# Sharing of the expert value rows between the Vector engine and the matmul path, widened from the last chunks to all later chunks, with the tile-finish wait adapted

A Trainium2 kernel in raw Bass, reviewed for correctness before it was run.

## The reference

~~~python
import jax, jax.numpy as jnp
from jax import lax
import numpy as np
import math
D_MODEL = 1024
BATCH = 1
SEQ = 512
DEPTH = 1
N_META = 16
POOL_WIDTH = D_MODEL // 2
POOL_WINDOWS = (2, 4, 8, 16)
POOL_GROUP = POOL_WIDTH // len(POOL_WINDOWS)
N_HEADS = 8
HEAD_DIM = 64
ATTN_WIDTH = N_HEADS * HEAD_DIM
Q_BLOCK = 128
RMS_EPS = 1e-6
IN_SIZES = (POOL_WIDTH, POOL_WIDTH, ATTN_WIDTH, ATTN_WIDTH, ATTN_WIDTH, ATTN_WIDTH, N_HEADS, D_MODEL, D_MODEL)
N_IN = 2 * POOL_WIDTH + 4 * ATTN_WIDTH + N_HEADS + 2 * D_MODEL
def _split_points():
    pts, acc = [], 0
    for s in IN_SIZES[:-1]:
        acc += s
        pts.append(acc)
    return pts
def rmsnorm(x, g):
    xf = x.astype(jnp.float32)
    xf = xf * lax.rsqrt(jnp.mean(xf * xf, axis=-1, keepdims=True) + RMS_EPS)
    return (xf * g.astype(jnp.float32)).astype(x.dtype)
def causal_multiscale_pool(u, pool_w, pool_scale):
    B, L, _ = u.shape
    groups = jnp.split(u, len(POOL_WINDOWS), axis=-1)
    pos = jnp.arange(L, dtype=jnp.float32)[:, None]
    pooled = []
    for w, ug in zip(POOL_WINDOWS, groups):
        uf = ug.astype(jnp.float32)
        c = jnp.cumsum(uf, axis=1)
        c_prev = jnp.pad(c, ((0, 0), (w, 0), (0, 0)))[:, :L]
        count = jnp.minimum(pos + 1.0, float(w))
        pooled.append((c - c_prev) / count - uf)
    p = jnp.stack(pooled, axis=2).astype(u.dtype)
    y = jnp.einsum('blgc,gcd->blgd', p, pool_w)
    return y.reshape(B, L, POOL_WIDTH) * pool_scale
def forgetting_attention(q, k, v, log_f):
    B, L, H, Dh = q.shape
    pad = (Q_BLOCK - L % Q_BLOCK) % Q_BLOCK
    padw = ((0, 0), (pad, 0), (0, 0), (0, 0))
    qp, kp, vp = jnp.pad(q, padw), jnp.pad(k, padw), jnp.pad(v, padw)
    c = jnp.cumsum(log_f, axis=1)
    c = jnp.transpose(jnp.pad(c, ((0, 0), (pad, 0), (0, 0))), (0, 2, 1))
    Lp = L + pad
    scale = 1.0 / np.sqrt(HEAD_DIM)
    outs = []
    for i in range(Lp // Q_BLOCK):
        q0, q1 = i * Q_BLOCK, (i + 1) * Q_BLOCK
        qb, kb, vb = qp[:, q0:q1], kp[:, :q1], vp[:, :q1]
        s = jnp.einsum('bqhd,bkhd->bhqk', qb, kb).astype(jnp.float32) * scale
        s = s + c[:, :, q0:q1, None] - c[:, :, None, :q1]
        q_idx = jnp.arange(q0, q1)[:, None]
        k_idx = jnp.arange(q1)[None, :]
        valid = (k_idx <= q_idx) & ((k_idx >= pad) | (k_idx == q_idx))
        s = jnp.where(valid, s, -jnp.inf)
        p = jax.nn.softmax(s, axis=-1)
        outs.append(jnp.einsum('bhqk,bkhd->bqhd', p.astype(vb.dtype), vb))
    o = jnp.concatenate(outs, axis=1)[:, pad:]
    return o
def hybrid_layer(x, norm_g, w_in, b_forget, pool_w, pool_scale, w_up_pool, w_up_attn, w_out):
    B, L, _ = x.shape
    h = rmsnorm(x, norm_g)
    proj = jnp.einsum('bld,dn->bln', h, w_in)
    u_pool, z_pool, q, k, v, z_attn, f_logit, g_pool, g_attn = jnp.split(proj, _split_points(), axis=-1)
    y_pool = causal_multiscale_pool(u_pool, pool_w, pool_scale) * jax.nn.silu(z_pool)
    q = q.reshape(B, L, N_HEADS, HEAD_DIM)
    k = k.reshape(B, L, N_HEADS, HEAD_DIM)
    v = v.reshape(B, L, N_HEADS, HEAD_DIM)
    log_f = jax.nn.log_sigmoid((f_logit + b_forget).astype(jnp.float32))
    y_attn = forgetting_attention(q, k, v, log_f).reshape(B, L, ATTN_WIDTH) * jax.nn.silu(z_attn)
    merged = (jax.nn.sigmoid(g_pool) * jnp.einsum('blc,cd->bld', y_pool, w_up_pool)
              + jax.nn.sigmoid(g_attn) * jnp.einsum('blc,cd->bld', y_attn, w_up_attn))
    return x + jnp.einsum('bld,de->ble', merged, w_out)
def first_inputs(seed: int = 0) -> dict:
    key = jax.random.key(seed)
    ks = jax.random.split(key, 12)
    f0 = sum(IN_SIZES[:6])
    x = jax.random.normal(ks[0], (BATCH, SEQ, D_MODEL), jnp.float32)
    meta_tokens = jax.random.normal(ks[1], (N_META, D_MODEL), jnp.float32)
    norm_g = 1.0 + 0.02 * jax.random.normal(ks[2], (DEPTH, D_MODEL), jnp.float32)
    w_in = jax.random.normal(ks[3], (DEPTH, D_MODEL, N_IN), jnp.float32) * D_MODEL ** -0.5
    w_in = w_in.at[:, :, f0:f0 + N_HEADS].multiply(0.1)
    b_forget = (jnp.linspace(1.0, 6.0, N_HEADS, dtype=jnp.float32)[None, :]
                + 0.1 * jax.random.normal(ks[4], (DEPTH, N_HEADS), jnp.float32))
    pool_w = jax.random.normal(ks[5], (DEPTH, len(POOL_WINDOWS), POOL_GROUP, POOL_GROUP), jnp.float32) * POOL_GROUP ** -0.5
    pool_scale = 1.0 + 0.1 * jax.random.normal(ks[6], (DEPTH, POOL_WIDTH), jnp.float32)
    w_up_pool = jax.random.normal(ks[7], (DEPTH, POOL_WIDTH, D_MODEL), jnp.float32) * POOL_WIDTH ** -0.5
    w_up_attn = jax.random.normal(ks[8], (DEPTH, ATTN_WIDTH, D_MODEL), jnp.float32) * ATTN_WIDTH ** -0.5
    w_out = jax.random.normal(ks[9], (DEPTH, D_MODEL, D_MODEL), jnp.float32) * D_MODEL ** -0.5
    final_norm_g = 1.0 + 0.02 * jax.random.normal(ks[10], (D_MODEL,), jnp.float32)
    return {"x": x, "meta_tokens": meta_tokens, "norm_g": norm_g, "w_in": w_in,
            "b_forget": b_forget, "pool_w": pool_w, "pool_scale": pool_scale,
            "w_up_pool": w_up_pool, "w_up_attn": w_up_attn, "w_out": w_out,
            "final_norm_g": final_norm_g}
def first_block(x, meta_tokens, norm_g, w_in, b_forget, pool_w, pool_scale, w_up_pool, w_up_attn, w_out, final_norm_g):
    B = x.shape[0]
    meta = jnp.broadcast_to(meta_tokens.astype(x.dtype)[None], (B, N_META, D_MODEL))
    h = jnp.concatenate([meta, x], axis=1)
    for l in range(DEPTH):
        h = hybrid_layer(h, norm_g[l], w_in[l], b_forget[l], pool_w[l], pool_scale[l],
                         w_up_pool[l], w_up_attn[l], w_out[l])
    h = rmsnorm(h, final_norm_g)
    return h[:, N_META:]
CHUNK = 64
TOKEN_BLOCK = 128
EPS = 1e-6
SB_HEADS = 8
SB_HEAD_DIM = 64
SB_WIDTH = SB_HEADS * SB_HEAD_DIM
MLA_HEADS = 8
MLA_NOPE_DIM = 64
MLA_ROPE_DIM = 32
MLA_QK_DIM = MLA_NOPE_DIM + MLA_ROPE_DIM
MLA_V_DIM = 64
MLA_Q_RANK = 384
MLA_KV_RANK = 256
MLA_WIDTH = MLA_HEADS * MLA_V_DIM
ROPE_THETA = 10000.0
MIX_WIDTH = SB_WIDTH + MLA_WIDTH
IN_SPLITS = (SB_WIDTH, 2 * SB_WIDTH, 3 * SB_WIDTH,
             3 * SB_WIDTH + MLA_Q_RANK,
             3 * SB_WIDTH + MLA_Q_RANK + MLA_KV_RANK)
IN_PROJ_WIDTH = 3 * SB_WIDTH + MLA_Q_RANK + MLA_KV_RANK + MLA_ROPE_DIM
PEER_HEADS = 8
PEER_N_KEYS = 128
PEER_N_EXPERTS = PEER_N_KEYS * PEER_N_KEYS
PEER_KEY_DIM = 256
PEER_HALF_DIM = PEER_KEY_DIM // 2
PEER_TOPK = 16
def rms_norm(x, g):
    xf = x.astype(jnp.float32)
    y = xf * lax.rsqrt(jnp.mean(xf * xf, axis=-1, keepdims=True) + EPS)
    return (y * g.astype(jnp.float32)).astype(x.dtype)
def rope(x, pos):
    r = x.shape[-1]
    half = r // 2
    inv_freq = 1.0 / (ROPE_THETA ** (jnp.arange(half, dtype=jnp.float32) * (2.0 / r)))
    ang = pos.astype(jnp.float32)[..., None] * inv_freq
    cos = jnp.cos(ang)[:, :, None, :]
    sin = jnp.sin(ang)[:, :, None, :]
    xf = x.astype(jnp.float32)
    x1, x2 = xf[..., :half], xf[..., half:]
    out = jnp.concatenate([x1 * cos - x2 * sin, x1 * sin + x2 * cos], axis=-1)
    return out.astype(x.dtype)
def to_query_blocks(q):
    b, s, h, d = q.shape
    return q.reshape(b, s // Q_BLOCK, Q_BLOCK, h, d).transpose(1, 0, 3, 2, 4)
def from_query_blocks(o):
    nb, b, qb, h, d = o.shape
    return o.transpose(1, 0, 2, 3, 4).reshape(b, nb * qb, h * d)
def stick_breaking_attention(q, k, v):
    b, s, h, d = q.shape
    nb = s // Q_BLOCK
    scale = d ** -0.5
    kpos = jnp.arange(s)
    def block(args):
        qi, bi = args
        z = jnp.einsum('bhqd,bshd->bhqs', qi, k,
                       preferred_element_type=jnp.float32) * scale
        qpos = bi * Q_BLOCK + jnp.arange(Q_BLOCK)
        strict = kpos[None, :] < qpos[:, None]
        log_fail = jnp.where(strict, jax.nn.log_sigmoid(-z), 0.0)
        later = lax.cumsum(log_fail, axis=3, reverse=True) - log_fail
        a = jnp.where(strict, jnp.exp(jax.nn.log_sigmoid(z) + later), 0.0)
        return jnp.einsum('bhqs,bshd->bqhd', a.astype(v.dtype), v)
    out = lax.map(block, (to_query_blocks(q), jnp.arange(nb)))
    return from_query_blocks(out)
def chunk_causal_softmax_attention(q, k, v):
    b, s, h, dq = q.shape
    nb = s // Q_BLOCK
    scale = dq ** -0.5
    kchunk = jnp.arange(s) // CHUNK
    def block(args):
        qi, bi = args
        sc = jnp.einsum('bhqd,bshd->bhqs', qi, k,
                        preferred_element_type=jnp.float32) * scale
        qchunk = (bi * Q_BLOCK + jnp.arange(Q_BLOCK)) // CHUNK
        allowed = kchunk[None, :] <= qchunk[:, None]
        p = jax.nn.softmax(jnp.where(allowed, sc, -jnp.inf), axis=-1)
        return jnp.einsum('bhqs,bshd->bqhd', p.astype(v.dtype), v)
    out = lax.map(block, (to_query_blocks(q), jnp.arange(nb)))
    return from_query_blocks(out)
def peer_ffn(h, w_q, sub_keys, u, v):
    b, s, d = h.shape
    nb = (b * s) // TOKEN_BLOCK
    k = PEER_TOPK
    def block(xt):
        q = (xt @ w_q).reshape(TOKEN_BLOCK, PEER_HEADS, 2, PEER_HALF_DIM)
        sc = jnp.einsum('thcd,chnd->thcn', q, sub_keys,
                        preferred_element_type=jnp.float32)
        top_s, top_i = lax.top_k(sc, k)
        cand_s = top_s[:, :, 0, :, None] + top_s[:, :, 1, None, :]
        cand_i = top_i[:, :, 0, :, None] * PEER_N_KEYS + top_i[:, :, 1, None, :]
        best_s, best_pos = lax.top_k(cand_s.reshape(TOKEN_BLOCK, PEER_HEADS, k * k), k)
        idx = jnp.take_along_axis(cand_i.reshape(TOKEN_BLOCK, PEER_HEADS, k * k),
                                  best_pos, axis=-1)
        g = jax.nn.softmax(best_s, axis=-1)
        pre = jnp.einsum('td,thkd->thk', xt, u[idx], preferred_element_type=jnp.float32)
        coef = (g * jax.nn.gelu(pre, approximate=False)).astype(v.dtype)
        return jnp.einsum('thk,thkd->td', coef, v[idx])
    out = lax.map(block, h.reshape(nb, TOKEN_BLOCK, d))
    return out.reshape(b, s, d)
def second_inputs(seed: int = 0) -> dict:
    key = jax.random.key(seed)
    ks = jax.random.split(key, 20)
    f32 = jnp.float32
    def w(k_, shape, fan_in):
        return jax.random.normal(k_, shape, f32) * (fan_in ** -0.5)
    def gain(k_, shape):
        return 1.0 + 0.02 * jax.random.normal(k_, shape, f32)
    x = jax.random.normal(ks[0], (BATCH, SEQ, D_MODEL), f32)
    offset = jax.random.randint(ks[1], (BATCH, 1), 0, 1024, dtype=jnp.int32)
    positions = (offset + jnp.arange(SEQ, dtype=jnp.int32)[None, :]).astype(jnp.int32)
    return {
        "x": x,
        "positions": positions,
        "attn_norm": gain(ks[2], (DEPTH, D_MODEL)),
        "w_in": w(ks[3], (DEPTH, D_MODEL, IN_PROJ_WIDTH), D_MODEL),
        "cq_norm": gain(ks[4], (DEPTH, MLA_Q_RANK)),
        "w_uq": w(ks[5], (DEPTH, MLA_Q_RANK, MLA_HEADS * MLA_QK_DIM), MLA_Q_RANK),
        "ckv_norm": gain(ks[6], (DEPTH, MLA_KV_RANK)),
        "w_ukv": w(ks[7], (DEPTH, MLA_KV_RANK, MLA_HEADS * (MLA_NOPE_DIM + MLA_V_DIM)), MLA_KV_RANK),
        "q_norm": gain(ks[8], (DEPTH, MLA_QK_DIM)),
        "k_norm": gain(ks[9], (DEPTH, MLA_QK_DIM)),
        "sb_out_norm": gain(ks[10], (DEPTH, SB_WIDTH)),
        "mla_out_norm": gain(ks[11], (DEPTH, MLA_WIDTH)),
        "w_o": w(ks[12], (DEPTH, MIX_WIDTH, D_MODEL), MIX_WIDTH),
        "ffn_norm": gain(ks[13], (DEPTH, D_MODEL)),
        "peer_w_q": w(ks[14], (DEPTH, D_MODEL, PEER_HEADS * PEER_KEY_DIM), D_MODEL),
        "peer_sub_keys": w(ks[15], (DEPTH, 2, PEER_HEADS, PEER_N_KEYS, PEER_HALF_DIM), PEER_HALF_DIM),
        "peer_u": w(ks[16], (DEPTH, PEER_N_EXPERTS, D_MODEL), D_MODEL),
        "peer_v": w(ks[17], (DEPTH, PEER_N_EXPERTS, D_MODEL), D_MODEL),
    }
def second_block(x, positions, attn_norm, w_in, cq_norm, w_uq, ckv_norm, w_ukv, q_norm, k_norm,
              sb_out_norm, mla_out_norm, w_o, ffn_norm, peer_w_q, peer_sub_keys, peer_u, peer_v):
    b, s, _ = x.shape
    for l in range(DEPTH):
        h = rms_norm(x, attn_norm[l])
        proj = h @ w_in[l]
        sb_q, sb_k, sb_v, cq, ckv, k_pe = jnp.split(proj, IN_SPLITS, axis=-1)
        sb = stick_breaking_attention(sb_q.reshape(b, s, SB_HEADS, SB_HEAD_DIM),
                                      sb_k.reshape(b, s, SB_HEADS, SB_HEAD_DIM),
                                      sb_v.reshape(b, s, SB_HEADS, SB_HEAD_DIM))
        q = (rms_norm(cq, cq_norm[l]) @ w_uq[l]).reshape(b, s, MLA_HEADS, MLA_QK_DIM)
        kv = (rms_norm(ckv, ckv_norm[l]) @ w_ukv[l]).reshape(b, s, MLA_HEADS, MLA_NOPE_DIM + MLA_V_DIM)
        k_nope, v = kv[..., :MLA_NOPE_DIM], kv[..., MLA_NOPE_DIM:]
        k_rot = jnp.broadcast_to(k_pe[:, :, None, :], (b, s, MLA_HEADS, MLA_ROPE_DIM))
        k = jnp.concatenate([k_nope, k_rot], axis=-1)
        q = rms_norm(q, q_norm[l])
        k = rms_norm(k, k_norm[l])
        q = jnp.concatenate([q[..., :MLA_NOPE_DIM], rope(q[..., MLA_NOPE_DIM:], positions)], axis=-1)
        k = jnp.concatenate([k[..., :MLA_NOPE_DIM], rope(k[..., MLA_NOPE_DIM:], positions)], axis=-1)
        mla = chunk_causal_softmax_attention(q, k, v)
        mixed = jnp.concatenate([rms_norm(sb, sb_out_norm[l]),
                                 rms_norm(mla, mla_out_norm[l])], axis=-1)
        x = x + mixed @ w_o[l]
        x = x + peer_ffn(rms_norm(x, ffn_norm[l]), peer_w_q[l], peer_sub_keys[l],
                         peer_u[l], peer_v[l])
    return x
def setup_inputs(seed=0):
    out = dict(first_inputs(seed))
    for name, value in second_inputs(seed + 1).items():
        if name != "x":
            out[name + "_2"] = value
    return out
def reference(
    x, meta_tokens, norm_g, w_in, b_forget, pool_w, pool_scale, w_up_pool, w_up_attn, w_out,
    final_norm_g, positions_2, attn_norm_2, w_in_2, cq_norm_2, w_uq_2, ckv_norm_2, w_ukv_2,
    q_norm_2, k_norm_2, sb_out_norm_2, mla_out_norm_2, w_o_2, ffn_norm_2, peer_w_q_2,
    peer_sub_keys_2, peer_u_2, peer_v_2,
):
    x = first_block(
        x, meta_tokens, norm_g, w_in, b_forget, pool_w, pool_scale, w_up_pool, w_up_attn, w_out,
        final_norm_g,
    )
    return second_block(
        x, positions_2, attn_norm_2, w_in_2, cq_norm_2, w_uq_2, ckv_norm_2, w_ukv_2, q_norm_2,
        k_norm_2, sb_out_norm_2, mla_out_norm_2, w_o_2, ffn_norm_2, peer_w_q_2, peer_sub_keys_2,
        peer_u_2, peer_v_2,
    )
_drawn_inputs = setup_inputs
def setup_inputs(seed=0):
    import zlib
    import numpy as np
    out = dict(_drawn_inputs(seed))
    spreads = {}
    factors = {'norm_g': 5.179,
     'attn_norm_2': 2.85,
     'cq_norm_2': 5.763,
     'ckv_norm_2': 3.749,
     'q_norm_2': 5.486,
     'k_norm_2': 6.265,
     'sb_out_norm_2': 5.436,
     'mla_out_norm_2': 5.411,
     'ffn_norm_2': 8.0,
     'peer_w_q_2': 5.318,
     'peer_sub_keys_2': 5.292,
     'peer_u_2': 5.856,
     'peer_v_2': 5.298}
    for name, (base, spread) in spreads.items():
        noise = np.random.default_rng([zlib.crc32(name.encode()), seed]).standard_normal(out[name].shape)
        drawn = base * np.exp(spread * noise) if base else spread * noise
        out[name] = __import__('jax').numpy.asarray(drawn.astype(out[name].dtype))
    for name, factor in factors.items():
        out[name] = (out[name] * factor).astype(out[name].dtype)
    return out
~~~

## The kernel before

This version passed the check below.

Parts that the change does not touch are left out, as marked.

~~~python
from contextlib import ExitStack
import numpy as np
import concourse.bass as bass
from concourse import mybir
ALU = mybir.AluOpType
ACT = mybir.ActivationFunctionType
F32 = mybir.dt.float32
BF16 = mybir.dt.bfloat16
U32 = mybir.dt.uint32
I32 = mybir.dt.int32
AX = mybir.AxisListType.X
P = 128
D = 1024
T = 512
NT = T // P
META = 16
L = META + T
KC = D // P
H = 8
HD = 64
CH = T // P
EPS = 1e-6
NEG = -1e30
BELOW = -3e38
CQ, CKV, ROPE = 384, 256, 32
LAT = CQ + CKV + ROPE
QK = 96
NK = 128
TOPK = 16
INV_FREQ = 1.0 / (np.float32(10000.0) ** (np.arange(ROPE // 2, dtype=np.float32) * np.float32(2.0 / ROPE)))
TWO_PI = 2 * np.pi
# ... lines 32 to 34 left out
MAGIC = 1.5 * 2**23
G = 2
TG = NT // G
W = TG * P
LG = META + W
SLOTS = 5
SW = 2048
EARLY_BUFS = 6
EARLY_CHUNKS = 16
LEAD = 3
LAG = 2
SHARED = 3
def build(nc, a, out):
    ctx = ExitStack()
    with ctx:
        def sb(name, shape, dt=F32):
            return ctx.enter_context(nc.sbuf_tensor("sb_" + name, shape, dt))
        def sem(name):
            return ctx.enter_context(nc.semaphore(name))
# ... lines 54 to 64 left out
        newton = sb("newton", [P, 2, 2 * H])
        pstat = sb("pstat", [P, 2, NT * H])
        negc = sb("negc", [H, L])
        freq = sb("freq", [P, ROPE // 2])
        trig = sb("trig", [P, 2, NT, ROPE // 2])
        angle = sb("angle", [P, 2, NT * ROPE // 2])
        posi = sb("posi", [P, NT], I32)
        posf = sb("posf", [P, NT])
        iota = sb("iota", [P, TOPK])
        utail = sb("utail", [P, CH, META])
        poolw = sb("poolw", [P, CH, P])
        f_w = sb("f_w", [P, KC, H])
        idx = sb("idx", [P, NT, H * TOPK], U32)
        soft = sb("soft", [P, NT, H * TOPK])
        coef = sb("coef", [P, NT, H * TOPK])
        wring = sb("wring", [P, SLOTS, SW])
        AW = nc.sbuf_bytes_remaining // 4 - 16
        arena = sb("arena", [P, AW])
        psum = ctx.enter_context(nc.psum_tensor("ps", [P, 8, 512], F32))
        def cut(at, *shape):
# ... lines 85 to 89 left out
            elif len(shape) == 3:
                v = v.rearrange("p (a b c) -> p a b c", a=shape[0], b=shape[1])
            return v
        at = 0
        x1 = cut(at, TG, D); at += TG * D
# ... lines 95 to 104 left out
        kT = cut(first_at, CH, L)
        vtok = cut(first_at + CH * L, NT, T)
        vmeta = cut(first_at + CH * L + NT * T, T)
        assert CH * L + NT * T + T <= at - first_at
        skT = cut(at, 2 * H, P); at += 2 * H * P
        sc = cut(at, 2 * H, P); at += 2 * H * P
# ... lines 111 to 130 left out
        PT = cut(gates_at + 2 * KC * W + 2 * L, 2, 5, P)
# ... lines 132 to 166 left out
        FIRST_KEYS = len(gathered)
        gathered += [cut(keys_at + n * D, D) for n in range((2 * (first_at - keys_at)) // D)]
        FIRST_LAYER = len(gathered)
        gathered += [cut(late_at + n * D, D) for n in range((layer_end - late_at) // D)]
        NB = len(gathered)
# ... lines 172 to 199 left out
        landed = [sem(f"gathered{i}") for i in range(NB)]
        u_used = sem("u_used"); v_used = sem("v_used"); vector_used = sem("vector_used"); gelu_done = sem("gelu_done")
        coef_done = sem("coef_done"); diag_done = sem("diag_done"); acc_done = sem("acc_done")
        acc_read = sem("acc_read"); out_sent = sem("out_sent")
# ... lines 204 to 212 left out
        def evac_count(tag):
            n = index[tag]
            by = plan[n][1]
            return evac_sem[by], sum(b == by for _, b in plan[:n + 1])
        def wait_evac(eng, tag):
            s, n = evac_count(tag)
# ... lines 219 to 221 left out
        def bank(tag):
            return psum[:, plan[index[tag]][0], :]
        def wait_bank(pe, tag):
            n = index[tag]
            before = [m for m in range(n) if plan[m][0] == plan[n][0]]
            if before:
                by = plan[before[-1]][1]
                pe.wait_ge(evac_sem[by], sum(b == by for _, b in plan[:before[-1] + 1]))
        GATES = [(s, c) for s in range(2) for c in range(KC // 2)]
        before_attention, dense_a, dense_v = {}, {}, {}
        for g in range(G):
# ... lines 233 to 290 left out
            if g == 0:
                for j in range(4):
                    ring(f"skT{j}", "A")
            dense_a[g] = sum(b == "A" for _, b in plan)
            dense_v[g] = sum(b == "V" for _, b in plan)
        PREP = [("xT", 0), ("xT", 1), ("q", 0), ("q", 1), ("s", 0), ("q", 2), ("s", 1), ("q", 3), ("s", 2), ("s", 3)]
        NP = len(PREP)
        PROJECT_AT = {2: (0, 1), 3: (2, 3)}
        PREP_AT = {5: (0, 1, 2), 6: (3, 4, 5), 7: (6, 7, 8)}
        w_in = a["w_in"][0]
        w_in2 = a["w_in_2"][0]
        def chunks(w):
            return w.rearrange("(c p) n -> p c n", p=P)
        U, Z, Q, K, V, ZA, F, G0, G1 = 0, 512, 1024, 1536, 2048, 2560, 3072, 3080, 4104
        units, where = [], {}
# ... lines 306 to 311 left out
        def dense(tag):
            return dense_done, index[tag] + 1
        for g in range(G):
            for name, c0, tag in (("zp", Z, f"zp{g}1"), ("u", U, "um" if g == 0 else f"u{g}1"),
# ... lines 316 to 322 left out
            weight(f"wup0{g}", chunks(a["w_up_pool"][0]), 2, dense(f"up1{g}3"))
            weight(f"wup1{g}", chunks(a["w_up_attn"][0]), 2, dense(f"up1{g}3"))
            weight(f"wout{g}", chunks(a["w_out"][0]), 2, dense(f"y{g}11"))
            weight(f"cqkv{g}", chunks(w_in2[:, 1536:2208]), 3, dense(f"ckv{g}1"))
            weight(f"sq{g}", chunks(w_in2[:, 0:512]), 4, dense(f"sq{g}1"))
            weight(f"uq{g}", chunks(a["w_uq_2"][0]), 2, dense(f"uq{g}11"))
            weight(f"ukv{g}", chunks(a["w_ukv_2"][0]), 2, dense(f"ukv{g}11"))
            weight(f"sk{g}", chunks(w_in2[:, 512:1024]), 4, dense(f"sk{g}1"))
            weight(f"sv{g}", chunks(w_in2[:, 1024:1536]), 4, dense(f"sv{g}1"))
            if g == 0:
                weight("subk", a["peer_sub_keys_2"][0].rearrange("c h n d -> n (c h) d"), 16, dense("skT3"))
            for t in range(TG * g, TG * g + TG):
                for kind in range(2):
                    weight(f"wo{kind}{t}", chunks(a["w_o_2"][0][512 * kind:512 * kind + 512]), 2,
                           (wo_done, 4 * t + 3 + kind))
                for j in range(4):
                    weight(f"pq{j}{t}", chunks(a["peer_w_q_2"][0][:, 512 * j:512 * j + 512]), 4,
                           (prep_mm, NP * t + PREP.index(("q", j)) + 1))
        def slot(n):
            src = units[n][0]
            c, w = src.shape[1], src.shape[2]
            return wring[:, n % SLOTS, 0:c * w].rearrange("p (c w) -> p c w", c=c)
        def wk(name, k):
            n, k0 = [(n, k0) for n, k0, hi in where[name] if k0 <= k < hi][0]
            return slot(n)[:, k - k0, :]
        def wait_weight(pe, name, k):
            for n, k0, _ in where[name]:
                if k == k0:
                    pe.wait_ge(w_landed[n % SLOTS], 16 * (n // SLOTS + 1))
        ATT = [(i, h) for i in range(NT) for h in range(H)]
        NA = TG * H
        def wo_bank(i, n):
            return (7, 4, 5, 6)[n] if i % TG == TG - 1 else 7
        def scores_of(t):
            if t % TG == 0:
                return sc
            if t < TG:
                return x1.rearrange("p a b -> p (a b)").rearrange("p (a b) -> p a b", b=P)
            return wring[:, (len(units) - 5) % SLOTS, :].rearrange("p (a b) -> p a b", b=P)
        def prep_ps(t, n):
            return psum[:, (0, 2, 1, 3)[n % 4] if t % TG == TG - 1 else 7, :]
        def meta_ps(n, i):
            if i < NT - 1:
                return psum[0:META, 4 + n % 2, 3 * P:4 * P]
            return psum[0:META, 2 * (n % 2) + 1, P:2 * P]
        CHUNKS = NT * H
        SEQ = [("u", k) for k in range(EARLY_CHUNKS)] + [("v", k) for k in range(LEAD)]
        v_next = LEAD
        for m in range(EARLY_CHUNKS, CHUNKS):
            SEQ.append(("u", m))
            for _ in range(2):
                if v_next <= m - LAG:
                    SEQ.append(("v", v_next))
                    v_next += 1
        SEQ += [("v", k) for k in range(v_next, CHUNKS)]
        assert sorted(SEQ) == sorted((kind, k) for kind in "uv" for k in range(CHUNKS))
        GATHERS = len(SEQ) * TOPK
        LATE = EARLY_CHUNKS * TOPK
        place = {item: n * TOPK for n, item in enumerate(SEQ)}
        def on_vector(k, j):
            return k >= CHUNKS - SHARED and j % 2 == 1
        v_at, taken = {}, {False: 0, True: 0}
        for k in range(CHUNKS):
            for j in range(TOPK):
                v_at[k, j] = taken[on_vector(k, j)]
                taken[on_vector(k, j)] += 1
        def buf(n):
            return n % EARLY_BUFS if n < LATE else (n - LATE) % NB
        turns, count_of, had, seen = [], {}, {}, {}
        for n in range(GATHERS):
            b = buf(n)
            had[n] = seen.get(b)
            count_of[n] = 16 * (sum(x == b for x in turns) + 1)
            turns.append(b)
            seen[b] = n
        def gather_of(n):
            kind, k = SEQ[n // TOPK]
            return kind, k, n % TOPK
        block = ctx.enter_context(nc.Block())
        @block.sync
        def _(sp):
            for n, (src, _) in enumerate(units):
                if n >= SLOTS:
                    sp.wait_ge(*units[n - SLOTS][1])
                if n == 2:
                    sp.wait_ge(x_in, 16 * (TG + 1))
                sp.dma_start(slot(n), src).then_inc(w_landed[n % SLOTS], 16)
            sp.wait_ge(x2_sent, 16 * TG)
            sp.wait_ge(wo_done, 4 * NT)
            sp.wait_ge(prep_evac, NP * NT)
            for t in range(TG):
                sp.dma_start(x2r[:, t, :], out[0, t * P:(t + 1) * P, :]).then_inc(x2_back, 16)
            for t in range(NT):
                sp.wait_ge(acc_read, t + 1)
                sp.dma_start(out[0, t * P:(t + 1) * P, :], ostage[:]).then_inc(out_sent, 16)
            sp.wait_ge(out_sent, 16 * NT)
        @block.gpsimd
        def _(gp):
            count = [0]
            def link(ins):
                count[0] += 1
                ins.then_inc(pool_chain, 1)
                gp.wait_ge(pool_chain, count[0])
            nc.gpsimd.memset(ones[:], 1.0)
            nc.gpsimd.memset(eps[:], EPS)
            nc.gpsimd.memset(eye8[:], 0.0)
            nc.gpsimd.memset(masks[:], 0.0)
            for j in range(ROPE // 2):
                nc.gpsimd.memset(freq[:, j:j + 1], float(INV_FREQ[j]))
            nc.gpsimd.memset(identb[:], 0.0)
            link(nc.gpsimd.memset(ident[:], 0.0))
            for m in (ident, identb):
                nc.gpsimd.affine_select(out=m[:], in_=m[:], compare_op=ALU.not_equal, fill=1.0, base=0,
                                        pattern=[[-1, P]], channel_multiplier=1)
            nc.gpsimd.affine_select(out=eye8[:], in_=eye8[:], compare_op=ALU.not_equal, fill=1.0, base=0,
                                    pattern=[[-1, H]], channel_multiplier=1)
            for m in range(2):
                nc.gpsimd.affine_select(out=masks[:, m, :], in_=masks[:, m, :], compare_op=ALU.is_ge, fill=NEG,
                                        base=-m, pattern=[[-1, P]], channel_multiplier=1)
            nc.gpsimd.iota(iota[:], [[1, TOPK]], base=0, channel_multiplier=0,
                           allow_small_or_imprecise_dtypes=True)
            link(nc.gpsimd.memset(masks[0:64, 2, 64:P], NEG))
            gp.sem_inc(consts, 1)
            def column(at, n, src):
                gp.dma_start(gains[:, at:at + n], src.rearrange("(c p) -> p c", p=P),
                             allow_slow_non_contiguous=True).then_inc(small_in, 16)
            gp.dma_start(f_w[:], chunks(w_in[:, F:F + H]), allow_slow_non_contiguous=True).then_inc(small_in, 16)
            gp.dma_start(gains[0:H, 40:41], a["b_forget"].rearrange("a h -> h a"),
                         allow_slow_non_contiguous=True).then_inc(small_in, 16)
            gp.dma_start(poolw[:], a["pool_w"][0].rearrange("g c d -> c g d")).then_inc(small_in, 16)
            column(GP, 4, a["pool_scale"][0])
# ... lines 454 to 459 left out
            gp.dma_start(posi[:], a["positions_2"].rearrange("a (t p) -> p (a t)", p=P),
                         allow_slow_non_contiguous=True).then_inc(small_in, 16)
            gp.dma_start(qk_gain[:, 0, :], a["q_norm_2"][0].partition_broadcast(P)).then_inc(small_in, 16)
            gp.dma_start(qk_gain[:, 1, :], a["k_norm_2"][0].partition_broadcast(P)).then_inc(small_in, 16)
            for n in range(GATHERS):
                kind, k, j = gather_of(n)
                if kind == "u" and j == 0:
                    gp.wait_ge(idx_ready, k + 1)
                if n == LATE + FIRST_KEYS:
# ... lines 469 to 471 left out
                if n == LATE + FIRST_LAYER:
                    gp.wait_ge(wo_done, 4 * NT)
                    gp.wait_ge(x2_added, 4 * NT)
                    gp.wait_ge(prep_evac, NP * NT)
                if had[n] is not None:
                    was, wk_, wj = gather_of(had[n])
                    if was == "u":
                        gp.wait_ge(u_used, TOPK * wk_ + wj + 1)
                    else:
                        gp.wait_ge(vector_used if on_vector(wk_, wj) else v_used, v_at[wk_, wj] + 1)
                table = a["peer_u_2" if kind == "u" else "peer_v_2"][0]
                t, s = k // H, (k % H) * TOPK + j
# ... lines 484 to 486 left out
        SMALL = 16 * 13
        @block.scalar
        def _(act):
# ... lines 490 to 499 left out
            def root(dst, src, scale=1.0):
                link(nc.scalar.activation(dst, src, ACT.Ln, bias=eps[0:src.shape[0], :], scale=scale))
                return nc.scalar.activation(dst, dst, ACT.Exp, scale=-0.5)
            def load_x(g):
                for t in range(TG):
# ... lines 505 to 524 left out
            def first_dense(g):
# ... lines 526 to 533 left out
                def pair(dst, c):
                    return dst[:, 2 * c:2 * c + 2, :]
                def halves(tag):
                    return bank(tag).rearrange("p (a b) -> p a b", a=2)
                for c in range(2):
                    wait_group(act, f"zp{g}{c}")
# ... lines 540 to 712 left out
            def second_attention(g):
# ... lines 714 to 739 left out
                for p in range(first, end):
# ... lines 741 to 761 left out
                    nc.scalar.activation(Pb2[:, 0, 0:w], Pb2[:, 0, 0:w], ACT.Exp).then_inc(exp2_done[0], 1)
                    if p % 2 == 0 and p > first:
                        squares(p // 2 - 1)
                copy_pT2(end - 1, 0)
# ... lines 766 to 776 left out
                for n in range(NP):
                    if n == 3 and g + 1 < G:
                        first_norm(g + 1)
                    if n == 2 and g + 1 == G:
                        for k in range(TG * H):
                            exp_soft(k)
# ... lines 783 to 798 left out
            act.dma_start(gains[:, GN:GN + 8], a["norm_g"][0].rearrange("(c p) -> p c", p=P),
                          allow_slow_non_contiguous=True).then_inc(gain_in, 16)
            first_norm(0)
            for g in range(G):
# ... lines 803 to 807 left out
            def diagonals(k):
                t, c = divmod(k, H)
                act.wait_ge(coef_done, k + 1)
                for j in range(TOPK):
                    if on_vector(k, j):
                        continue
                    n, s = v_at[k, j], c * TOPK + j
# ... lines 815 to 818 left out
            k = TG * H
            for kind, m in SEQ[EARLY_CHUNKS:]:
                if kind == "v":
                    if m == CHUNKS - LAG:
                        exp_soft(CHUNKS - 1)
                        gelu(CHUNKS - 1, CHUNKS)
                    diagonals(m)
                else:
# ... lines 827 to 832 left out
        def _(dve):
# ... lines 834 to 843 left out
            def refine(r, total, n=1):
# ... lines 845 to 848 left out
                link(nc.vector.scalar_tensor_tensor(r, t1, 1.5, r, ALU.add, ALU.mult))
            routed = [0] * NT
            dense_over = [False]
            early_over = [False]
# ... lines 853 to 884 left out
                cols = slice(h * TOPK, (h + 1) * TOPK)
                nc.vector.tensor_tensor(soft[:, t, cols], best[:], best[:, 0:1].to_broadcast([P, TOPK]),
                                        ALU.subtract).then_inc(soft_in, 1)
                nc.vector.tensor_scalar(posab[:, 0, :], posn[:], 4, None, ALU.logical_shift_right)
                link(nc.vector.tensor_scalar(posab[:, 1, :], posn[:], TOPK - 1, None, ALU.bitwise_and))
                link(nc.vector.tensor_copy(posf2[:], posab[:]))
                yield
                for half in range(2):
                    last = nc.vector.tensor_tensor(onehot[:, half], posf2[:, half, :].unsqueeze(2)
                                                   .to_broadcast([P, TOPK, TOPK]),
                                                   iota[:].unsqueeze(1).to_broadcast([P, TOPK, TOPK]), ALU.is_equal)
                link(last)
                for half in range(2):
                    last = nc.vector.tensor_tensor(onehot[:, half], onehot[:, half], topif[:, half, :].unsqueeze(1)
                                                   .to_broadcast([P, TOPK, TOPK]), ALU.mult)
                link(last)
                yield
                link(nc.vector.tensor_reduce(idxf[:, 0:2, :].rearrange("p a b -> p (a b)"),
                                             onehot.rearrange("p a b c -> p (a b) c"), AX, ALU.add))
                link(nc.vector.scalar_tensor_tensor(idxf[:, 2, :], idxf[:, 0, :], float(NK), idxf[:, 1, :], ALU.mult,
                                                    ALU.add))
                nc.vector.tensor_copy(idx[:, t, cols], idxf[:, 2, :]).then_inc(idx_ready, 1)
                topped[0] += 1
                yield
            def dots(k):
                t, c = divmod(k, H)
                for j in range(TOPK):
                    n = place["u", k] + j
                    s = c * TOPK + j
                    dve.wait_ge(landed[buf(n)], count_of[n])
                    nc.vector.tensor_tensor_reduce(out=gathered[buf(n)][:], in0=gathered[buf(n)][:],
                                                   in1=xn[:, t % TG, :], scale=1.0, scalar=0.0, op0=ALU.mult,
                                                   op1=ALU.add, accum_out=coef[:, t, s:s + 1]).then_inc(u_used, 1)
                    yield
            def weigh(k):
                t, c = divmod(k, H)
                cols = slice(c * TOPK, (c + 1) * TOPK)
                dve.wait_ge(soft_exp, k + 1)
                link(nc.vector.reciprocal(pstat[:, 1, k:k + 1], pstat[:, 0, k:k + 1]))
                dve.wait_ge(gelu_done, k + 1)
                nc.vector.scalar_tensor_tensor(coef[:, t, cols], coef[:, t, cols], pstat[:, 1, k:k + 1],
                                               soft[:, t, cols], ALU.mult, ALU.mult).then_inc(coef_done, 1)
            def rows_of_tile(t):
                return x2r[:, t, :] if t < TG else x1[:, t % TG, :]
            def added(k):
                t, c = divmod(k, H)
                for j in range(TOPK):
                    if not on_vector(k, j):
                        continue
                    n = place["v", k] + j
                    s = c * TOPK + j
                    dve.wait_ge(landed[buf(n)], count_of[n])
                    if v_at[k, j]:
                        dve.wait_ge(vector_used, v_at[k, j])
                    nc.vector.scalar_tensor_tensor(rows_of_tile(t), gathered[buf(n)][:], coef[:, t, s:s + 1],
                                                   rows_of_tile(t), ALU.mult, ALU.add).then_inc(vector_used, 1)
            def finish(t):
                dve.wait_ge(acc_done, t + 1)
                if t < TG:
                    dve.wait_ge(x2_back, 16 * TG)
                if t == NT - 1:
                    dve.wait_ge(vector_used, taken[True])
                if t:
                    dve.wait_ge(out_sent, 16 * t)
                rows_of = rows_of_tile(t)
                nc.vector.tensor_tensor(ostage[:], rows_of, psum[:, 4 + 2 * (t % 2):6 + 2 * (t % 2), :]
                                        .rearrange("p a b -> p (a b)"), ALU.add).then_inc(acc_read, 1)
            def experts():
                def tops_of(*ks):
                    for k in ks:
                        while k % H >= routed[k // H]:
                            yield
                        yield from prep_top(k)
                yield from tops_of(*range(H))
                yield from dots(0)
                for k in range(1, 1 + H // 2):
                    yield from tops_of(H + 2 * k - 2, H + 2 * k - 1)
                    yield from dots(k)
                for k in range(1 + H // 2, 2 * H):
                    yield from dots(k)
                early_over[0] = True
                yield from tops_of(*range(2 * H, 2 * H + 6))
                while not dense_over[0]:
                    yield
                finished_tiles = 0
                k_w = 2 * H
                for kind, k in SEQ[EARLY_CHUNKS:]:
                    if kind == "u":
                        if k + 6 < CHUNKS:
                            yield from tops_of(k + 6)
                        yield from dots(k)
                        while k_w <= (CHUNKS - 1 if k == CHUNKS - 1 else k - LAG):
                            weigh(k_w)
                            k_w += 1
                        continue
                    added(k)
                    if k % H == 4 and k > H:
                        finish(finished_tiles)
                        finished_tiles += 1
                for t in range(finished_tiles, NT):
                    finish(t)
            stream = experts()
            def side(n):
                for _ in range(n):
                    next(stream, None)
            def first_norm(g):
                dve.wait_ge(x_in, 16 * (TG + 1) if g == 0 else 16 * (2 * TG + 1))
                dve.wait_ge(norm_rms, 1 if g == 0 else 3)
                refine(stat[:, 8 + TG * g:8 + TG * g + TG], stat[:, TG * g:TG * g + TG])
                for t in range(TG):
                    nc.vector.tensor_scalar(xs[:, t, :], xs[:, t, :], stat[:, 8 + TG * g + t:9 + TG * g + t], None,
                                            ALU.mult).then_inc(xn_done, 1)
                if g == 0:
                    dve.wait_ge(norm_rms, 2)
                    refine(stat[0:META, 12:13], stat[0:META, 4:5])
                    nc.vector.tensor_scalar(xmeta[0:META, :], xmeta[0:META, :], stat[0:META, 12:13], None, ALU.mult)\
                        .then_inc(xn_done, 1)
            def first_dense(g):
                dve.wait_ge(gain_in, 16)
                for c in (1, 3):
                    wait_group(dve, f"hT{g}{c}")
                    freed(nc.vector.tensor_tensor(hT[:, 2 * c:2 * c + 2, META:LG],
# ... lines 1007 to 1085 left out
            def first_attention(g):
# ... lines 1087 to 1098 left out
                for n in range(first, end):
# ... lines 1100 to 1103 left out
                    if n >= 4:
                        dve.wait_ge(norm_done, n - 3)
                    nc.vector.tensor_reduce(stat[:, 96 + n % 4:97 + n % 4], s_ps[:, 0:w], AX, ALU.max, negate=True)\
                        .then_inc(max_done, 1)
                    if n > first:
                        normalise(n - 1)
                    if n >= first + 4 and n % 2 == 0:
                        gated(n - 3)
                    side(6)
# ... lines 1113 to 1118 left out
            def first_output(g):
                for c in range(4):
                    for s in range(2):
                        tag = f"up{s}{g}{c}"
                        wait_group(dve, tag)
                        if s == 0 and c == 0:
                            wait_evac(dve, f"g{g}13")
                        z = gate[:, s, 2 * c:2 * c + 2, :].rearrange("p a b -> p (a b)")
# ... lines 1127 to 1168 left out
            def angles():
                dve.wait_ge(consts, 1)
                dve.wait_ge(small_in, SMALL)
                link(nc.vector.tensor_copy(posf[:], posi[:]))
                for t in range(NT):
                    link(nc.vector.tensor_scalar(trig[:, 1, t, :], freq[:], posf[:, t:t + 1], None, ALU.mult))
                turns_ = 1 / TWO_PI
# ... lines 1176 to 1244 left out
            def second_attention(g):
# ... lines 1246 to 1275 left out
                def latent_max(p):
                    w = (ATT[p][0] + 1) * P
                    dve.wait_ge(s2_done[1], p + 1)
                    link(nc.vector.tensor_reduce(stat[:, 108:109], psum[:, 2 + p % 2, 0:w], AX, ALU.max, negate=True))
                    nc.vector.tensor_scalar(stat[:, 96 + p % 4:97 + p % 4], stat[:, 108:109], QK ** -0.5, None,
                                            ALU.mult).then_inc(ml_max, 1)
                latent_max(first)
                for p in range(first, end):
# ... lines 1284 to 1299 left out
                    if p + 1 < end:
                        latent_max(p + 1)
                    if i % TG and h == 1:
                        mean_squares(i - 1)
                    side(2)
                    dve.wait_ge(exp2_done[1], p + 1)
                    link(nc.vector.reciprocal(stat[:, 104 + p % 4:105 + p % 4], stat[:, 100 + p % 4:101 + p % 4]))
                    nc.vector.tensor_scalar(Pb2[:, 1, 0:w], Pb2[:, 1, 0:w], stat[:, 104 + p % 4:105 + p % 4],
                                            None, ALU.mult).then_inc(ml_norm, 1)
                    if h % 2 == 0 and p > first:
                        outputs(p // 2 - 1)
                    if i % TG:
# ... lines 1312 to 1336 left out
            for g in range(G):
# ... lines 1338 to 1343 left out
                second_attention(g)
            dense_over[0] = True
            for _ in stream:
                pass
        @block.tensor
        def _(pe):
            def mm(o, l, r, start, stop):
                return nc.tensor.matmul(o, l, r, start=start, stop=stop)
            def finished(ins):
                ins.then_inc(dense_done, 1)
            def first_dense(g):
# ... lines 1355 to 1380 left out
                def feature_major(name, meta=None):
                    w = f"{name}{g}"
                    for c in range(CH):
# ... lines 1384 to 1391 left out
                        if c % 2:
                            finished(last)
                    if meta and g == 0:
                        wait_bank(pe, meta)
                        for c in range(CH):
# ... lines 1397 to 1427 left out
                for c in range(CH):
                    tag = f"pm{g}{c // 2}"
                    pe.wait_ge(pooled, (CH + 1) * g + 1 + c + 1)
                    if c % 2 == 0:
                        wait_bank(pe, tag)
                    last = mm(bank(tag)[:, (c % 2) * W:(c % 2 + 1) * W], poolw[:, c, :], uT[:, c, META:LG], True, True)
                    if c % 2:
                        finished(last)
                feature_major("za")
            def first_attention(g):
                first, end = NA * g, NA * g + NA
                for by in "AV":
                    pe.wait_ge(evac_sem[by], sum(b == by for _, b in plan[:before_attention[g]]))
                pe.wait_ge(decay_done, g + 1)
                def scores1(n):
                    i, h = ATT[n]
                    if n >= 2:
                        pe.wait_ge(exp_done, n - 1)
                        if ATT[n - 2][0] == NT - 1:
                            pe.wait_ge(pT_copied, n - 1)
                    b, lo = 2 * (n % 2), HD * (h % 2)
                    q = qT[lo:lo + HD, h // 2, (i % TG) * P:(i % TG + 1) * P]
                    w = (i + 1) * P
                    mb, mc = (b, w) if i < NT - 1 else (b + 1, 0)
                    for o, k0, k1 in ((psum[:, b, 0:w], META, META + w), (psum[:, mb, mc:mc + META], 0, META)):
                        mm(o, q, kT[lo:lo + HD, h // 2, k0:k1], True, False)
                        last = mm(o, eye8[:, h:h + 1].to_broadcast([H, P]), negc[:, k0:k1], False, k0 == 0)
                        if k0:
                            last = mm(o[:, i * P:w], identb[:], masks[:, 0, :], False, True)
                    last.then_inc(s_done, 1)
                def transposes1(n):
# ... lines 1459 to 1467 left out
                def values1(n):
                    i, h = ATT[n]
                    pe.wait_ge(pT_copied, n + 1)
                    if n % 2 == 0 and n:
                        pe.wait_ge(y_done, n // 2)
                    o = psum[HD * (h % 2):HD * (h % 2) + HD, 6, 0:P]
                    hc = slice(h * HD, (h + 1) * HD)
                    mm(o, vmeta[0:META, hc], PT[0:META, n % 2, 4, :], True, False)
                    for j in range(i + 1):
                        last = mm(o, vtok[:, j, hc], PT[:, n % 2, j, :], False, j == i)
# ... lines 1478 to 1501 left out
            def first_output(g):
# ... lines 1503 to 1523 left out
                for t in range(TG):
                    for e in range(2):
                        wait_bank(pe, f"y{g}{t}{e}")
                        for k in range(KC):
                            pe.wait_ge(merged_done, 4 * g + k // 2 + 1)
                            if t == 0 and e == 0:
                                wait_weight(pe, f"wout{g}", k)
                            last = mm(bank(f"y{g}{t}{e}"), gate[:, 0, k, t * P:(t + 1) * P],
                                      wk(f"wout{g}", k)[:, 512 * e:512 * e + 512], k == 0, k == KC - 1)
                        finished(last)
            def second_dense(g):
# ... lines 1535 to 1556 left out
                def token_major(tag, name, t, lo, hi):
                    wait_bank(pe, tag)
                    for k in range(KC):
                        if t == 0 and lo == 0:
                            wait_weight(pe, name, k)
                        last = mm(bank(tag)[:, 0:hi - lo], x2T[:, k, t * P:(t + 1) * P], wk(name, k)[:, lo:hi],
# ... lines 1563 to 1578 left out
                for t in range(TG):
                    wait_evac(pe, f"ckvT{g}{t}")
                    for base, n, w in (("uq", 3, 4 * QK), ("ukv", 2, 512)):
                        name = f"{base}{g}"
                        for j in range(2):
                            tag = f"{base}{g}{t}{j}"
                            wait_bank(pe, tag)
                            for k in range(n):
                                if t == 0 and j == 0:
                                    wait_weight(pe, name, k)
                                last = mm(bank(tag)[:, 0:w], latT[:, 5 * (t % 2) + (k if n == 3 else 3 + k), :],
# ... lines 1590 to 1614 left out
            def second_attention(g):
                first, end = NA * g, NA * g + NA
                def scores2(p):
# ... lines 1618 to 1622 left out
                    for kind in range(2):
# ... lines 1624 to 1626 left out
                        for part in range(i // TG + 1):
                            ks = (sk[part][lo:lo + HD, h // 2, :], mk[part][0:QK, h, :])[kind]
                            c0, c1 = W * part, min(w, W * part + W)
                            mm(o[:, c0:c1], qs[kind], ks[:, 0:c1 - c0], True, c1 < w)
                        mm(o[:, i * P:(i + 1) * P], identb[:], masks[:, 1 + kind, :], False, True)\
                            .then_inc(s2_done[kind], 1)
                def transposes2(p):
# ... lines 1634 to 1642 left out
                def values2(p):
                    i, h = ATT[p]
                    if h % 2 == 0 and p:
                        pe.wait_ge(osq_done, p // 2)
                        pe.wait_ge(og_done, p)
                    if h == 0 and i:
                        pe.wait_ge(oms_done, i)
                    for kind in range(2):
# ... lines 1651 to 1656 left out
                def sums(q):
                    pe.wait_ge(osq_done, q + 1)
                    pe.wait_ge(og_done, 2 * q + 2)
                    for kind in range(2):
                        at = 2 * P + CH * kind + q % CH
                        last = mm(psum[:, 6, at:at + 1], osq[:, q % 2, kind, :], ones[:], True, True)
                    last.then_inc(oss_done, 1)
                def project(i, n):
# ... lines 1665 to 1668 left out
                    elif n == 0:
# ... lines 1670 to 1672 left out
                        pe.wait_ge(pT2_copied[1], end)
                    if i % TG == TG - 1 and n == 3:
                        pe.wait_ge(oms_done, i + 1)
                    pe.wait_ge(og_done, 2 * CH * (i + 1))
# ... lines 1677 to 1682 left out
                def prepare(t, n):
# ... lines 1684 to 1709 left out
                    else:
                        pe.wait_ge(prep_evac, base + PREP.index(("q", j)) + 1)
                        for c in range(4):
                            h, half = divmod(4 * j + c, 2)
                            last = mm(o[:, c * P:(c + 1) * P], pq[:, j % 2, c, :], skT[:, H * half + h, :], True, True)
                    last.then_inc(prep_mm, 1)
                scores2(first)
                scores2(first + 1)
                for p in range(first, end):
                    i, h = ATT[p]
                    if h % 2 == 1 and p >= first + 3:
                        sums((p - 3) // 2)
                    if p > first:
# ... lines 1723 to 1739 left out
            for g in range(G):
# ... lines 1741 to 1744 left out
                second_attention(g)
            pe.wait_ge(x2_added, 4 * NT)
            def weighted(k):
                t, c = divmod(k, H)
                last_row = max(r for r in range(H * TOPK) if not on_vector(H * t + r // TOPK, r % TOPK))
                for j in range(TOPK):
                    if on_vector(k, j):
                        continue
                    n = place["v", k] + j
                    s = c * TOPK + j
                    m = v_at[k, j]
                    if s == 0 and t >= 2:
                        pe.wait_ge(acc_read, t - 1)
                    pe.wait_ge(diag_done, m + 1)
# ... lines 1759 to 1763 left out
                    if s == last_row:
                        pe.wait_ge(v_used, m + 1)
                        pe.sem_inc(acc_done, 1)
            for k in range(CHUNKS):
                weighted(k)
def kernel(**inputs):
# ... lines 1770 to 1775 left out
    for name, value in inputs.items():
        v = _np.ascontiguousarray(value)
        arrays[f"in_{name}"] = v
        aps[name] = nc.dram_tensor(f"in_{name}", v.shape, _mybir.dt.from_np(v.dtype), kind="ExternalInput").ap()
    out = nc.dram_tensor("out_0", (1, T, D), F32, kind="ExternalOutput").ap()
    build(nc, aps, out)
    return _run(nc, [arrays], core_ids=[0]).results[0]["out_0"]
~~~

## The change

The weighted sum of gathered expert value rows runs mostly on TensorE through diagonal matmuls, and the Vector engine takes the odd rows of the last three chunks. This version also gives the Vector engine every fourth row of chunks 16 to 28, so that ScalarE builds fewer diagonals and TensorE runs fewer matmuls. Vector rows are accumulated in place into the residual rows of tiles 2 and 3. `finish` now waits, for each tile, on the cumulative count of Vector rows up to the end of that tile before it adds the PSUM sum.

~~~diff
--- before.py
+++ after.py
@@ -379,9 +379,9 @@
         GATHERS = len(SEQ) * TOPK
         LATE = EARLY_CHUNKS * TOPK
         place = {item: n * TOPK for n, item in enumerate(SEQ)}
         def on_vector(k, j):
-            return k >= CHUNKS - SHARED and j % 2 == 1
+            return k >= EARLY_CHUNKS and j % (2 if k >= CHUNKS - SHARED else 4) == 1
         v_at, taken = {}, {False: 0, True: 0}
         for k in range(CHUNKS):
             for j in range(TOPK):
                 v_at[k, j] = taken[on_vector(k, j)]
@@ -941,10 +941,11 @@
             def finish(t):
                 dve.wait_ge(acc_done, t + 1)
                 if t < TG:
                     dve.wait_ge(x2_back, 16 * TG)
-                if t == NT - 1:
-                    dve.wait_ge(vector_used, taken[True])
+                mine = sum(on_vector(k, j) for k in range(H * t + H) for j in range(TOPK))
+                if mine:
+                    dve.wait_ge(vector_used, mine)
                 if t:
                     dve.wait_ge(out_sent, 16 * t)
                 rows_of = rows_of_tile(t)
                 nc.vector.tensor_tensor(ostage[:], rows_of, psum[:, 4 + 2 * (t % 2):6 + 2 * (t % 2), :]
~~~

## The check

The check is the build for the chip, then a run in the instruction-level simulator with its race detector on. The run must end, and the outputs must be finite and agree with the reference within bounds. The ways it can end:

A. it passes
B. a data race: two accesses to the same memory (SBUF, PSUM or DRAM) that nothing orders, a PSUM bank conflict among them
C. a semaphore race: a wait that different increments can meet, or an increment or clear that is not ordered with a wait and can change what the wait sees
D. deadlock or hang: instructions wait on each other for ever, whether the build finds the cycle, the simulator stops, or the run times out
E. NaN or inf turns up in an output or on the way
F. wrong values: finite, but they differ from the reference by more than the check allows
G. a read of memory that was never written or still holds another tile's data, or an access out of bounds
H. the build refuses the kernel: no space, an operand or instruction that the hardware rules do not allow, or a check of the builder such as low-precision accumulation
I. the chip stops the program with an error

## The review, before the run

**Row counts.** `on_vector` now takes 13 × 4 = 52 rows in chunks 16–28 and 3 × 8 = 24 in chunks 29–31, so `taken[True]` is 76. In `finish`, `mine` sums over `range(H * t + H)`, which is cumulative: 0, 0, 32, 76. `finish(2)` follows `added(28)`, so 32 is reachable. Safe.

**Matmul side.** Row 0 of every chunk stays on TensorE. `last_row` is 127 for tile 2 (15 % 4 = 3) and 126 for tile 3. `v_at` renumbers both streams, and ScalarE and TensorE skip by the same predicate. Safe.

**Accumulation target.** Chunks from 16 belong to tiles 2 and 3, so `rows_of_tile` gives `x1`, never the read-back `x2r`. `x1[:, 0]` already had to survive until `finish(2)`. The in-place chain is ordered by `dve.wait_ge(vector_used, v_at[k, j])`. Safe.

**Gather buffers and deadlock.** Before reuse, gpsimd waits on `vector_used` or `v_used` by the same predicate. The Vector engine consumes in `SEQ` order, and a buffer's earlier user is always earlier in `SEQ`. No cycle found.

**Coefficients: the doubtful place.** `added(k)` reads `coef[:, t, s:s + 1]` as its per-partition scalar. `weigh(k)` writes it, also on the Vector engine. `weigh` ends with a `scalar_tensor_tensor` that increments `coef_done` and is not wrapped in `link`. ScalarE waits for it in `diagonals` (`act.wait_ge(coef_done, k + 1)`). `added` waits only on `landed` and `vector_used`.

The outcome therefore depends on what lies between the two. With `LEAD = 3` and `LAG = 2`, `SEQ` takes two value chunks per step until it catches up:
- m=22 gives v15, v16.
- m=26 gives v23, v24.
- m=27 gives only v25, m=28 gives v26, m=29 gives v27, m=30 gives v28, m=31 gives v29, and then v30 and v31 follow.

At `u` m the Vector engine runs `weigh(m - 2)` after the dots.
- Chunk 16 is weighed at u18 and added after u22. Later `link(nc.vector.reciprocal(...))` waits cover it.
- Chunk 24 is weighed at u26, but `added(23)` lies between. The `vector_used` wait in `added(24)` then covers an instruction issued after the write.
- Chunk 25 is weighed at the end of u27, and the next Vector instruction is row 1 of `added(25)`. `weigh(25)` writes `coef[:, 3, 16:32]`, and that row reads column 17.

At that row the wait is `vector_used >= 36`, met by the last row of chunk 24, which was issued before `weigh(25)`. The `landed` wait cannot help either, because the gather depends only on earlier buffer users and none of them follows `weigh(25)`. So nothing orders the write before the read. Chunks 26, 27 and 28 repeat the pattern.

The old version escaped this. Its first Vector chunk was 29, and u31 runs `weigh(29)`, `weigh(30)` and `weigh(31)` together. The linked reciprocal of `weigh(30)` covered chunk 29, and later waits covered chunks 30 and 31.

Engine order does not excuse the hazard. The Trainium skill's page "VectorE: DVE Perf Modes" says the drain is not a visibility fence and that a `[P,1]` result used as the next op's scalar operand is read stale without a semaphore. The kernel itself puts `link` on dependent Vector operations and waits on its own `vector_used`. A race detector that demands those waits should report this pair. A `dve.wait_ge(coef_done, k + 1)` in `added` would close it.

**Numerics.** Only the summation order and the rounding change. No new allocation, shape or dtype appears.

Least trust: `added(25)` straight after `weigh(25)`.

Chances: A 10%, B 82%, C 2%, D 2%, E 0.5%, F 2%, G 0.5%, H 0.5%, I 0.5%.

Forecast: B.

## The result

The version failed with a data race.

~~~text
RaceCondition: Single-core race (core 0)
READ(sb_coef) without proper synchronization with prior op WRITE(sb_coef) which is DVE instruction #2576, but this READ is only synchronized with DVE instructions through #2575.
Prior Instruction I-10897 : DVE TensorScalarPtr wait:S[gelu_done]>=26 out=[dt.float32@sb_coef_set+400:[[512, 128], [1, 16]]] in=[dt.float32@sb_coef_set+400:[[512, 128], [1, 16]], dt.float32@sb_pstat_set+57:[[64, 128], [1, 1]], dt.float32@sb_soft_set+400:[[512, 128], [1, 16]]] op0=AluOpType.mult reverse0=False op1=AluOpType.mult reverse1=False apply_transpose=False is_tensor_scalar_addr=False is_scalar_tensor_tensor=True is_tensor_tensor_scan=False negate_second_output=False  update:S[coef_done]++1
Current Instruction I-10900 : DVE TensorScalarPtr wait:S[vector_used]>=36 out=[dt.float32@sb_arena_set+1024:[[37968, 128], [1, 1024]]] in=[dt.float32@sb_arena_set+25072:[[37968, 128], [1, 1024]], dt.float32@sb_coef_set+401:[[512, 128], [1, 1]], dt.float32@sb_arena_set+1024:[[37968, 128], [1, 1024]]] op0=AluOpType.mult reverse0=False op1=AluOpType.add reverse1=False apply_transpose=False is_tensor_scalar_addr=False is_scalar_tensor_tensor=True is_tensor_tensor_scan=False negate_second_output=False  update:S[vector_used]++1
~~~

## The repair

A later version passed the same check. Against the failing version:

~~~diff
--- before.py
+++ after.py
@@ -927,18 +927,19 @@
             def rows_of_tile(t):
                 return x2r[:, t, :] if t < TG else x1[:, t % TG, :]
             def added(k):
                 t, c = divmod(k, H)
                 for j in range(TOPK):
                     if not on_vector(k, j):
                         continue
                     n = place["v", k] + j
                     s = c * TOPK + j
+                    dve.wait_ge(coef_done, k + 1)
                     dve.wait_ge(landed[buf(n)], count_of[n])
                     if v_at[k, j]:
                         dve.wait_ge(vector_used, v_at[k, j])
                     nc.vector.scalar_tensor_tensor(rows_of_tile(t), gathered[buf(n)][:], coef[:, t, s:s + 1],
                                                    rows_of_tile(t), ALU.mult, ALU.add).then_inc(vector_used, 1)
             def finish(t):
                 dve.wait_ge(acc_done, t + 1)
                 if t < TG:
                     dve.wait_ge(x2_back, 16 * TG)
~~~

## Why

**The fault.** `weigh(k)` scales the coefficients in place with a `scalar_tensor_tensor` that ends in `.then_inc(coef_done, 1)`. It is not wrapped in `link`. `added(k)` then reads one of those columns as its per-partition scalar, `coef[:, t, s:s + 1]`. Before that read it waits only on `landed` and `vector_used`, so nothing in `added` names the write.

**The message.** The write starts at `sb_coef_set+400` and covers 16 columns. 400 = 3 × 128 + 16, so t = 3, c = 1 and k = 25. The other numbers agree: `gelu_done` >= 26 is k + 1, and `sb_pstat_set+57` is 32 + 25.

The read is at 401, which is row j = 1 of the same chunk. Its wait `vector_used` >= 36 is `v_at[25, 1]`: nine chunks, 16 to 24, of four Vector rows each.

**Order of events.** With `LEAD = 3` and `LAG = 2`, `SEQ` issues two value chunks per step until the step of `u` 26, which is followed by v23 and v24. After that only one fits: `u` 27 is followed by v25.

On the Vector engine the stretch reads: the rows of `added(24)`, `dots(27)`, then `weigh(25)` with its linked reciprocal and its `coef` write, then `added(25)`. The 36th `vector_used` increment comes from the last row of chunk 24, issued before `weigh(25)`. The gather that `landed` stands for waits on an earlier user of its buffer, which does not depend on that write.

The last DVE operation known to be complete is therefore the one just ahead of the write. The tool says so: the write is #2576 and the read is synchronized "through #2575". By code order #2575 is the linked reciprocal, though the message does not name it.

**Why it appeared now.** The earlier chunks are covered by accident. `weigh(24)` is followed by `added(23)`, whose increments `added(24)` waits for. In the version before, Vector rows began at chunk 29. `weigh(29)`, `weigh(30)` and `weigh(31)` all run at `u` 31, so later linked reciprocals and `vector_used` waits covered them.

The widened `on_vector` gave Vector rows to chunks 25 to 28, which are weighed and added back to back. By the same count 26, 27 and 28 are exposed too. The run stopped at 25, so those are not run.

**The repair.** One line removes the fault: `dve.wait_ge(coef_done, k + 1)` in `added`. `weigh(k)` raises `coef_done` from its own write, and `diagonals` already uses the count k + 1 for the same chunk. For chunk 25 the wait is for 26, which only `weigh(25)` supplies.

This is a cure, not a silencer: the semaphore is raised by the write itself. It cannot deadlock, because `weigh(k)` precedes `added(k)` in the same engine's order and does not depend on it. The wait stands inside the row loop; after a chunk's first Vector row it is already met.

The new `mine` wait in `finish` and the `on_vector` predicate both stay in the version that passed. The predicate exposed the missing wait, and `finish` has no part in the fault.

**Not settled.** No run shows whether the simulated values of the failing version would have been right.

## On a chip

Probably harmful, but not shown for this kernel: the Trainium skill's page "VectorE: DVE Perf Modes" reports that a `[P,1]` result used as the very next Vector op's scalar operand is read stale when no semaphore stands between them. Here the first Vector row of an exposed chunk could be weighted with the unscaled coefficient. The measured case was a `tensor_reduce` result rather than this pair, and a long stall on `landed` might let the write land first.

## The review in hindsight

The forecast was right in letter, place and mechanism. The deciding step was to expand `SEQ` trip by trip instead of trusting engine order. That showed where the schedule drops from two value chunks per step to one, and so where `weigh(25)` comes directly before `added(25)`.

The count `vector_used >= 36` and column 17 of `coef` (offset 401) both reappear in the tool's message. Explaining why the old chunks 29 to 31 escaped also fits the fact that the version before passed. The wait the review proposed is the line the repair adds. No real flaw shows in the steps that matter.

## What to carry to other kernels

When work is moved from one engine to another, list every wait the old consumer made and check, for each, whether the new consumer needs it and makes it. Here ScalarE waited on `coef_done`, and the Vector engine did not. A producer on the same engine does not excuse the missing wait: the Trainium skill says the Vector drain is not a visibility fence. If the old range passed, work out whether a wait covered it or the schedule merely put other synchronized operations in between, and repeat that count at the points where the schedule changes its rate.
